# A change to a kernel

A Trainium2 kernel in Tile. Each change is traced through the code before it is run; then its result is given, and at the end why.

## The inputs

From the reference program:

~~~python
D_MODEL = 1024
BATCH = 1
SEQ = 512
DEPTH = 2
N_MIXERS = 2
N_GDN_LAYERS = (DEPTH + N_MIXERS - 1) // N_MIXERS
N_MLA_LAYERS = DEPTH // N_MIXERS
GDN_HEADS = 8
GDN_HEAD_DIM = 128
GDN_KEY_DIM = GDN_HEADS * GDN_HEAD_DIM
GDN_VALUE_DIM = GDN_HEADS * GDN_HEAD_DIM
GDN_CONV = 4
GDN_CHUNK = 64
GDN_IN = 2 * GDN_KEY_DIM + 2 * GDN_VALUE_DIM + 2 * GDN_HEADS
MLA_HEADS = 8
MLA_NOPE = 128
MLA_ROPE = 64
MLA_V = 128
MLA_Q_RANK = 384
MLA_KV_RANK = 256
MLA_IN = MLA_Q_RANK + MLA_KV_RANK + MLA_ROPE
ROPE_THETA = 10000.0
Q_BLOCK = 128
D_FF = ((8 * D_MODEL + 3 * 256 - 1) // (3 * 256)) * 256
N_MOD = 6
EPS = 1e-6
DEPTH_2 = 1
RET_HEADS = 4
RET_QK_DIM = 128
RET_V_DIM = 256
RET_CHUNK = 128
ATTN_Q_HEADS = 16
ATTN_KV_HEADS = 2
ATTN_HEAD_DIM = 64
WINDOW = 128
ATTN_BLOCK = 128
D_FF_2 = -(-8 * D_MODEL // (3 * 256)) * 256
RET_QK = RET_HEADS * RET_QK_DIM
RET_V = RET_HEADS * RET_V_DIM
ATTN_Q = ATTN_Q_HEADS * ATTN_HEAD_DIM
ATTN_KV = ATTN_KV_HEADS * ATTN_HEAD_DIM
def setup_inputs(seed=0):
    out = dict(first_inputs(seed))
    for name, value in second_inputs(seed + 1).items():
        if name != "x":
            out[name + "_2"] = value
    return out
def setup_inputs(seed=0):
    import zlib
    import numpy as np
    out = dict(_drawn_inputs(seed))
    spreads = {}
    factors = {'gdn_norm_g': 3.941,
     'mla_q_norm_g': 8.0,
     'mla_kv_norm_g': 7.739,
     'ln1_g_2': 3.765,
     'b_in_2': 2.796,
     'ret_norm_g_2': 8.0,
     'attn_sinks_2': 64.0,
     'ln2_g_2': 12.15,
     'lnf_g_2': 7.718}
    for name, (base, spread) in spreads.items():
        noise = np.random.default_rng([zlib.crc32(name.encode()), seed]).standard_normal(out[name].shape)
        drawn = base * np.exp(spread * noise) if base else spread * noise
        out[name] = __import__('jax').numpy.asarray(drawn.astype(out[name].dtype))
    for name, factor in factors.items():
        out[name] = (out[name] * factor).astype(out[name].dtype)
    return out
~~~

## The kernel

This version passes the check below. Parts that the changes do not touch are left out, as marked.

~~~python
import itertools
import math
from contextlib import ExitStack, nullcontext
import numpy as np
import concourse.bacc as bacc
import concourse.bass as bass
import concourse.tile as tile
from concourse import mybir
from concourse.bass_utils import run_bass_kernel_spmd
F32 = mybir.dt.float32
F32R = mybir.dt.float32r
I32 = mybir.dt.int32
# ... lines 13 to 16 left out
P = 128
T = 512
D = 1024
# ... lines 20 to 26 left out
def shape_constants():
# ... lines 28 to 33 left out
    for s in (32,):
        same = (i[:, None] // (2 * s)) == (i[None, :] // (2 * s))
        low = ((i[:, None] // s) % 2 == 1) & ((i[None, :] // s) % 2 == 0)
        sq.append((same & low) * 1.0)
# ... lines 38 to 93 left out
    def __init__(self, ap, lo=0, hi=None):
        self.ap, self.lo, self.hi = ap, lo, ap.shape[2] if hi is None else hi
# ... lines 96 to 106 left out
def mm3(nc, ps, whi, wlo, hhi, hlo, first, last):
    nc.tensor.matmul(ps, whi, hhi, start=first, stop=False)
    nc.tensor.matmul(ps, whi, hlo, start=False, stop=False)
    nc.tensor.matmul(ps, wlo, hhi, start=False, stop=last)
class Loom:
    def __init__(self):
        self.t = 0.0
    def run(self, chains, filler, side=None, every=4):
        at = {g: self.t for g in chains}
        count, tries = 0, 0
        while at:
            ready = [g for g in at if at[g] <= self.t]
            for g in ready:
# ... lines 120 to 127 left out
            if ready:
# ... lines 129 to 147 left out
class Norm:
    late = False
    def __init__(self, net, gain, shift=None, pre=None, fresh=None):
        self.net, self.gain, self.shift, self.pre = net, gain, shift, pre
        self.scales = [1.0] if pre is None else [1.0, pre]
        self.acc = [net.nm.tile([P, T], F32, name=f"acc{i}", bufs=1) for i in range(len(self.scales))]
        self.last = [None] * len(self.scales)
        self.h = ([], [])
    def add(self, n, half=None):
# ... lines 157 to 159 left out
        for i, s in enumerate(self.scales):
            sc = s if isinstance(s, float) else s[:, n:n + 1]
            if n == 0:
                nc.scalar.activation(self.acc[i][:, cols], x, AF.Square, scale=sc)
                continue
            sq = net.nm.tile([P, T], F32, name="sq", bufs=3)[:, cols]
            nc.scalar.activation(sq, x, AF.Square, scale=sc)
# ... lines 167 to 172 left out
        ps = net.s("ssps")
# ... lines 174 to 180 left out
    def steps(self, half):
# ... lines 182 to 184 left out
        ps = self.sums(half)
# ... lines 186 to 188 left out
        for k in range(KD):
# ... lines 190 to 195 left out
            t = net.nm.tile([P, T // 2], F32, name="nt", bufs=4)
            nc.vector.scalar_tensor_tensor(t, x, self.gain[:, k:k + 1], rb[0], op0=ALU.mult, op1=ALU.mult)
            if k % 2:
                nc.scalar.activation(t, t, AF.Identity, bias=self.shift[:, k:k + 1])
                net.split(hi, lo, t, pool=True)
# ... lines 201 to 216 left out
        out = []
        for r in rs:
            dg = net.nm.tile([P, 2, P], F32, name="dg")
            for c in range(2):
                nc.vector.tensor_scalar(dg[:, c, :], net.ident, r[:, c:c + 1], None, op0=ALU.mult)
            ps = net.s("bcps")
            nc.tensor.matmul(ps[:, 0:256], net.ones, dg.rearrange("p c t -> p (c t)"), start=True, stop=True)
            out.append((r, ps[:, 0:256]))
        return out
class LateNorm(Norm):
    late = True
    def __init__(self, net, gain, pre=None):
        super().__init__(net, gain, None, pre)
        self.row = net.nm.tile([P, T], F32, name="nrow", bufs=1)
        self.col = net.cst.tile([P, NC4], F32, name="ncol" if pre is None else "ncol2")
    def add(self, n, half=None):
        super().add(n, half)
        net, nc = self.net, self.net.nc
        cols = slice(0, T) if half is None else HALF[half]
        if len(self.h[0]) == n:
            hi, lo = net.hpair(n)
            self.h[0].append(hi)
            self.h[1].append(lo)
        x, g, hi, lo = net.xT[n][:, cols], self.gain[:, n:n + 1], self.h[0][n][:, cols], self.h[1][n][:, cols]
        nc.scalar.activation(hi, x, AF.Copy, scale=g)
        nc.vector.scalar_tensor_tensor(lo, x, g, hi.bitcast(F32), op0=ALU.mult, op1=ALU.subtract)
    def steps(self, half):
        net, nc = self.net, self.net.nc
        cols, ns = HALF[half], len(self.scales)
        ps = self.sums(half)
        yield 0.86 * ns, 6 if ns == 1 else 12
        out = self.rows(ps)
        nc.vector.tensor_copy(self.col[:, 2 * half:2 * half + 2], out[0][0])
        nc.scalar.copy(self.row[:, cols], out[0][1])
        yield 0.43 * ns, 0
        if self.pre is not None:
            for k in range(KD):
                x = net.xT[k][:, cols]
                nc.vector.scalar_tensor_tensor(x, x, self.pre[:, k:k + 1], out[1][1], op0=ALU.mult, op1=ALU.mult)
class Net:
    def __init__(self, tc, I, es):
        self.tc, self.nc, self.I, self.es = tc, tc.nc, I, es
        self.cst = self.pool("cst", 1, es)
        self.sm = self.pool("sm", 4, es)
        self.adp = self.pool("adp", 1, es)
        self.hp = self.pool("hp", 8, es)
        self.xp = self.pool("xp", KD, es)
        self.pp = self.pool("pp", 3, es, space=PSUM)
        self.sp = self.pool("sp", 5, es, space=PSUM)
        self.wide, self.turn, self.lopool, self.quick, self.behind = False, 0, False, False, None
        es.enter_context(tc.manual_schedule(engines={mybir.EngineType.PE}))
    def pool(self, name, bufs, es, **k):
        if k.get("space") is None:
            k["reuse_waits"] = "tile"
# ... lines 271 to 277 stand in the diff
                r = next(gen, END)
            if r is END:
                return
            yield r
    def x(self, name="x"):
        return self.xp.tile([P, T], F32, name=name, tag="x")
    def ps(self, name="ps"):
        if self.wide:
            return self.s(name)
        return self.bank(name)
    def bank(self, name):
        return self.pp.tile([P, T], F32, name=name, tag="pp")
    def s(self, name="sps"):
        self.turn += 1
        if self.wide and self.turn % 8 < 3:
            return self.bank(name)
        return self.sp.tile([P, T], F32, name=name, tag="sp")
    def constants(self):
        nc, I, cst = self.nc, self.I, self.cst
        self.ones = cst.tile([P, P + 232], F32, name="ones")[:, 0:P]
        nc.vector.memset(self.ones, 1.0)
        self.sq = cst.tile([P, 3, P], F32, name="c_sq")
        self.ident, self.triu, self.mneg_up = (self.sq[:, i, :] for i in range(3))
        col = cst.tile([P, 2], F32, name="c_col")
        nc.scalar.dma_start(col, I["c_col"])
        self.invf, self.ropesign = col[:, 0:1], col[:, 1:2]
    def W(self, name, layer=0):
        return Weight(self.I[name][layer])
    def start(self, pool, small, ab, specs):
        nc, I, sm = self.nc, self.I, self.sm
        xs, xt = [], []
        for k in range(0, KD, 2):
            xt.append(pool.tile([P, 2, T], F32, name="xt", bufs=4))
            nc.sync.dma_start(xt[-1], I["xT"][:, k:k + 2, :])
            xs.extend(xt[-1][:, i, :] for i in range(2))
        vec = self.cst.tile([P, NCOL], F32, name="columns")
        self.crow = self.cst.tile([P, D], F32, name="crow")
        nc.sync.dma_start(self.sq[:, 0, :], I["c_sq"][:, 0, :])
        nc.sync.dma_start(self.crow, I["c"].broadcast_to([P, D]))
        nc.sync.dma_start(vec, I["columns"])
        self.v, at = {}, 0
        for key, _, n in COLUMNS:
            self.v[key] = vec[:, at:at + n]
            at += n
        self.adab, self.bin = self.v["adab"], self.v["bin"]
        with self.tc.high_priority(offset=1000):
            acc = pool.tile([P, 2, T], F32, name="xacc")
            for k in range(NC4):
                sq = acc if k == 0 else pool.tile([P, 2, T], F32, name="xsq", bufs=3)
                if k < NC4 - 1:
                    nc.scalar.activation(sq, xt[k], AF.Square)
                else:
                    nc.vector.tensor_tensor(sq[:, 0, :], xt[k][:, 0, :], xt[k][:, 0, :], op=ALU.mult)
                    nc.scalar.activation(sq[:, 1, :], xt[k][:, 1, :], AF.Square)
# ... lines 332 to 345 left out
            for c in range(NC4):
                if c % 2:
                    lasta = nc.scalar.activation(dg[:, c, :], self.ident, AF.Copy, scale=rs[:, c:c + 1])
# ... lines 349 to 353 left out
            nc.scalar.copy(row, ps)
# ... lines 355 to 365 left out
        raw = self.cst.tile([P, 2, KD], F32, name="modraw")
        g = self.cst.tile([P, KD], F32, name="gm00")
        h, ws = ([], []), []
        nf = len(specs)
        order = ["w", 0, "w", 1, 2, "w", 3, "w", 4, 5, 6, 7]
        def load(k):
            ws.append([pool.tile([P, D], F32, name="adaw", bufs=8) for _ in range(2)])
            for v, t in enumerate(ws[-1]):
                nc.sync.dma_start(t, I["ada_w"][0, 8 * v + k])
        def reduce(k):
            for v, t in enumerate(ws[k]):
                nc.vector.tensor_tensor_reduce(t, t, self.crow, 1.0, 0.0, ALU.mult, ALU.add, raw[:, v, k:k + 1])
        def columns(k):
            nc.vector.tensor_tensor(self.mod[:, 0, 0:2, k], raw[:, :, k], self.adab[:, 0:16].rearrange("p (v k) -> p v k", v=2)[:, :, k], op=ALU.add)
# ... lines 380 to 382 left out
        def upper(k):
# ... lines 384 to 386 left out
            nc.scalar.activation(hi, xs[k], AF.Identity, scale=g[:, k:k + 1], bias=self.mod[:, 0, 0, k:k + 1])
            nc.scalar.activation(xs[k], xs[k], AF.Identity, scale=g[:, k:k + 1], bias=self.mod[:, 0, 0, k:k + 1])
        def lower(k):
            (nc.gpsimd if k in [1, 3, 5] else nc.vector).tensor_tensor(h[1][k], xs[k], h[0][k].bitcast(F32), op=ALU.subtract)
        with self.tc.manual_schedule(engines={mybir.EngineType.DVE, mybir.EngineType.Pool, mybir.EngineType.Activation}):
            big, self.wp = self.wp, small
            ah, al = self.panel(ab)
            self.wp = big
# ... lines 395 to 400 left out
                    mm3(nc, pss[i], wh[k], wl[k], h[0][k], h[1][k], k == 0, k == KD - 1)
                upto[i] = max(to, upto[i])
            for e in order:
                if e == "w":
                    self.lopool = len(wts) - 1 in [0, 1, 2]
                    wts.append(self.cols(*specs[len(wts) - 1]))
                    upto.append(0)
                    if len(h[0]) > 1:
                        products(len(wts) - 2, len(h[0]) - 1)
                    continue
                load(e)
                reduce(e)
                if e == 0:
                    normed(0)
                if e:
                    lower(e - 1)
                columns(e)
                if e + 1 < KD:
                    normed(e + 1)
                upper(e)
                for i in range(len(wts)):
                    products(i, e)
            lower(KD - 1)
            for i in range(len(wts)):
                products(i, KD)
        self.lopool = False
        nc.scalar.dma_start(self.sq[:, 1:3, :], I["c_sq"][:, 1:3, :])
        nc.vector.tensor_scalar(self.convh, self.convh, 0.5, None, op0=ALU.mult)
        return h, pss[0], pss[1:]
    def rsqrt(self, x, n, out=None, name="rs"):
        nc, sm = self.nc, self.sm
        y = out if out is not None else sm.tile([P, n], F32, name=name + "y")
        t = sm.tile([P, n], F32, name=name + "t", tag="rst")
        nc.vector.tensor_scalar(y.bitcast(I32), x.bitcast(I32), -0.5, float(0x5F3759DF), op0=ALU.mult, op1=ALU.add)
        for _ in range(3):
            nc.vector.scalar_tensor_tensor(t, y, -0.5, y, op0=ALU.mult, op1=ALU.mult)
            nc.vector.tensor_tensor(t, t, x, op=ALU.mult)
            nc.vector.scalar_tensor_tensor(y, t, 1.5, y, op0=ALU.add, op1=ALU.mult)
        return y
    def ada(self, layer, vecs):
        nc = self.nc
        while self.behind is None:
            yield
        for v in vecs:
            raw = self.sm.tile([P, KD], F32, name="adaraw", bufs=2)
            for k in range(KD):
                wt = self.adp.tile([P, D], F32, name="adaw", bufs=2)
                nc.sync.dma_start(wt, self.I["ada_w"][layer, 8 * v + k])
                yield
                with self.tc.issue_after(self.behind):
                    nc.vector.tensor_tensor_reduce(wt, wt, self.crow, 1.0, 0.0, ALU.mult, ALU.add, raw[:, k:k + 1])
            o = (layer * 6 + v) * KD
            nc.vector.tensor_tensor(self.mod[:, layer, v, :], raw, self.adab[:, o:o + KD], op=ALU.add)
# ... lines 454 to 459 stand in the diff
        assert kc * n <= 1024
        raw = self.wr.tile([P, kc, n], F32, name="wraw", tag="wraw", align_bytes=self.align)
        at = 0
        for w in ws:
            nc.sync.dma_start(raw[:, :, at:at + w.shape[2]], w)
            at += w.shape[2]
# ... lines 466 to 477 stand in the diff
        a, out = 0, ([], [])
        for m in range(-(-w.kn // step)):
            b = a + -(-(w.kn - a) // (-(-w.kn // step) - m))
            hi, lo = self.panel(w.tiles(a, b, c, n))
            out[0].extend(hi[:, i, :] for i in range(b - a))
            out[1].extend(lo[:, i, :] for i in range(b - a))
            a = b
        return out
    def proj(self, ps, wt, h, cols=slice(0, T), ks=None):
        n = len(wt[0])
        for k in range(n) if ks is None else ks:
            mm3(self.nc, ps[:, cols], wt[0][k], wt[1][k], h[0][k][:, cols], h[1][k][:, cols], k == 0, k == n - 1)
            yield
    def stream(self, specs):
        nxt = specs[0][0]()
        for i, (_, h, done, *when) in enumerate(specs):
            while when and not when[0]():
                yield None
            wt, ps = nxt, self.ps()
            n = len(wt[0])
            for k, _ in enumerate(h(ps, wt) if callable(h) else self.proj(ps, wt, h)):
                if k == min(1, n - 1) and i + 1 < len(specs):
                    nxt = specs[i + 1][0]()
                if k < n - 1:
                    yield Q3
            done(ps)
            yield Q3
    def w(self, a, c=0, n=P):
        return lambda: self.cols(a, c, n)
    def hpair(self, k):
        hi = self.hp.tile([P, T], F32R, name=f"hhi{k}", tag="hhi")
        lo = self.hp.tile([P, T], F32R, name=f"hlo{k}", tag="hlo")
        return hi, lo
    def gain(self, layer, i):
        g = self.cst.tile([P, KD], F32, name=f"gm{layer}{i}")
        self.nc.vector.scalar_tensor_tensor(g, self.mod[:, layer, 3 * i + 1, :], 1.0,
                                            self.v[("mix", "ffn")[i]][:, KD * layer:KD * (layer + 1)], op0=ALU.add, op1=ALU.mult)
        return g
    def add_to_x(self, n, ps, gate, cols=slice(0, T)):
        x = self.xT[n][:, cols]
        if gate is None:
            self.nc.vector.tensor_tensor(x, ps[:, cols], x, op=ALU.add)
        else:
            self.nc.vector.scalar_tensor_tensor(x, ps[:, cols], gate if isinstance(gate, float) else gate[:, n:n + 1], x, op0=ALU.mult, op1=ALU.add)
    def residual(self, w, h, gate, norm, firsts=(), side=lambda: None, pre=None, nh=4):
        pre, wt, fw = pre or {}, {}, []
        loom, done, ready = Loom(), {}, {}
        kn = w.kn
        last = list(range(KD - nh, KD))
        out = []
        def get(n):
            self.lopool, self.off = n >= 8, 16 if n >= KD - nh else 0
            if n < KD and n not in wt:
# ... lines 531 to 533 left out
            self.lopool, self.off = False, 0
        def products():
# ... lines 536 to 549 left out
            for half, cols in enumerate(HALF):
# ... lines 551 to 558 left out
                done[half] = loom.t + (3 if half else 1.2)
                if norm.late:
                    ready[half] = loom.t + 1.8
# ... lines 562 to 564 left out
            for half, cols in enumerate(HALF):
                while ready.get(half, 1e9) > loom.t:
# ... lines 567 to 571 left out
        def statistics(half):
            while done.get(half, 1e9) > loom.t:
                yield 0, 0.3
            yield from norm.steps(half)
            ready.setdefault(half, loom.t + 1.5)
        f = products()
        loom.run([self.first(statistics(0)), self.first(statistics(1))], f)
        loom.t += 10
# ... lines 580 to 584 left out
        ps = self.s(name)
        return [ps[:, 0:256], ps[:, 256:512]]
    def tr4(self, src):
        ps = self.s("trps")
# ... lines 589 to 591 left out
    def gdn_gates(self, pool, ps):
        nc, I = self.nc, self.I
        abT = self.g_gh("abT")[0:16, :]
        nc.vector.tensor_copy(abT, ps[0:16, :])
        ps = self.s("abps2")
# ... lines 597 to 618 left out
        nc.scalar.activation(beta, ab[:, :, 8:16], AF.Exp, scale=-1.0)
# ... lines 620 to 623 left out
        ps = self.s("gcps")
# ... lines 625 to 637 left out
    def gdn_conv(self, t1, ps, ch):
        nc = self.nc
        y, z = t1("cy"), t1("cz")
        if self.quick:
            ps, raw = t1("craw"), ps
            nc.scalar.copy(ps, raw)
        w = lambda i: self.convh[:, i, ch:ch + 1]
        nc.scalar.activation(y, ps, AF.Copy, scale=w(3))
        if ch >= 16:
            for i in (2, 1, 0):
                nc.vector.scalar_tensor_tensor(y[:, 3 - i:T], ps[:, 0:T - 3 + i], w(i), y[:, 3 - i:T], op0=ALU.mult, op1=ALU.add)
        else:
            nc.scalar.activation(z[:, 1:T], ps[:, 0:T - 1], AF.Copy, scale=w(2))
            nc.gpsimd.memset(z[:, 0:1], 0.0)
            nc.vector.scalar_tensor_tensor(y[:, 2:T], ps[:, 0:T - 2], w(1), y[:, 2:T], op0=ALU.mult, op1=ALU.add)
            nc.vector.scalar_tensor_tensor(z[:, 3:T], ps[:, 0:T - 3], w(0), z[:, 3:T], op0=ALU.mult, op1=ALU.add)
            nc.gpsimd.tensor_tensor(y, y, z, op=ALU.add)
        nc.scalar.activation(z, y, AF.Tanh)
        nc.vector.scalar_tensor_tensor(y, z, 1.0, y, op0=ALU.add, op1=ALU.mult)
        return y
    def gdn_keys(self, h, hl, q, k, lp, st):
# ... lines 659 to 673 left out
        junk = self.g_hd.tile([P, 2, T], mybir.dt.bfloat16, name="junk", tag="junk", bufs=1)
# ... lines 675 to 677 left out
        nc.scalar.copy(st.kraw, kps)
# ... lines 679 to 684 left out
        st.b = b = self.g_hd.tile([P, 4, NC4], F32, name="gb", bufs=8)
# ... lines 686 to 691 left out
        st.nt, st.at = self.g_gh("nt"), dm
# ... lines 693 to 704 left out
    def gdn_invert(self, n, lp, out):
# ... lines 706 to 709 left out
        xp = self.g_pr.tile([n, 1024], F32, name="xp")
# ... lines 711 to 713 left out
        for j in range(31):
# ... lines 715 to 717 left out
            for r, e in cut:
                a = e - r
                t = self.g_pr.tile([n, 160], F32, name="xt_", tag="xt_", bufs=2)[:, 0:a * m].rearrange("p (i m) -> p i m", i=a)
# ... lines 721 to 738 left out
    def gdn_head(self, h, st, v, sg, sc, scans, done):
        nc, sm = self.nc, self.sm
        t2 = self.g_t2
# ... lines 742 to 744 left out
        def scaled(out, ps, col):
            for c, cs in enumerate(CS):
                nc.scalar.activation(out[:, cs], ps[:, cs], AF.Copy, scale=col[:, c:c + 1])
# ... lines 748 to 768 left out
        up, low = slice(0, 64), slice(64, P)
        y2 = t2("iy")
        yps = self.s("yps")
        for cs in CS:
            nc.tensor.matmul(yps[low, cs][:, up], nt[up, cs][:, low], x[up, cs][:, up], start=True, stop=True)
        nc.vector.tensor_copy(v4(y2)[low, :, up], v4(yps)[low, :, up])
        yield 0.5, 1.2
        p2 = self.s("p2")
        for cs in CS:
            nc.tensor.matmul(p2[up, cs][:, up], y2[low, cs][:, up], xt[low, cs][:, low], start=True, stop=True)
        nc.vector.tensor_tensor(v4(xt)[up, :, low], v4(p2)[up, :, up], v4(xt)[up, :, low], op=ALU.add)
# ... lines 780 to 783 left out
        for cs in CS[1:]:
            nc.tensor.matmul(wps[:, cs], kg[:, cs], xt[:, cs], start=True, stop=True)
        u, wt = vt, kg
        scaled(u, ups, b[:, 0, :])
        nc.scalar.copy(wt[:, P:T], wps[:, P:T])
        yield 1.5, 1
        while self.scans >= scans():
            yield 0, Q3
        self.scans += 1
        ops = self.s("o_ps")
        S = None
        for c, cs in enumerate(CS):
            vn = u[:, cs]
            if c:
                nc.tensor.matmul(sc[:, 0:P], wt[:, cs], S, start=True, stop=True)
                vn = self.g_hd.tile([P, P], F32, name="vn", bufs=LANES)
                nc.vector.scalar_tensor_tensor(vn, sc, b[:, 1, c:c + 1], u[:, cs], op0=ALU.mult, op1=ALU.add)
                nc.tensor.matmul(ops[:, cs], st.qd[:, cs], S, start=True, stop=False)
                yield 0.43, 0.9
            if c < 3:
                nc.tensor.matmul(sc, kd[:, cs], vn, start=True, stop=True)
                S2 = self.g_hd.tile([P, P], F32, name="S", bufs=LANES + 1)
                if c:
                    nc.vector.scalar_tensor_tensor(S2, S, gl[:, c:c + 1], sc, op0=ALU.mult, op1=ALU.add)
                else:
                    nc.vector.tensor_copy(S2, sc)
                S = S2
            nc.tensor.matmul(ops[:, cs], st.at[:, cs], vn, start=c == 0, stop=True)
            yield 0.43, 0.6
        m = sm.tile([P, NC4], F32, name="gos")
        junk = self.g_hd.tile([P, 2, T], mybir.dt.bfloat16, name="junk2", tag="junk", bufs=1)
        for c, cs in enumerate(CS):
            nc.scalar.activation(junk[:, 0, cs], ops[:, cs], AF.Square, accum_out=m[:, c:c + 1])
        nc.vector.scalar_tensor_tensor(m, m, 1.0 / 128, b[:, 3, :], op0=ALU.mult, op1=ALU.add)
        rs = self.rsqrt(m, NC4, name="gor")
        ot = u
        scaled(ot, ops, rs)
        yield 0, 10
        otp = self.tr4(ot)
        o = self.g_gh("of")
        nc.vector.scalar_tensor_tensor(o, otp, self.g_gh_, sg, op0=ALU.mult, op1=ALU.mult)
        self.scans -= 1
        yield 0.43, 0
        done(o)
    def gdn(self):
        nc, I = self.nc, self.I
        w = self.W("gdn_w_in")
        R = dict(side="right")
        tile_ = lambda pool, tag: lambda name: pool.tile([P, T], F32, name=name, tag=tag)
        with ExitStack() as es, ExitStack() as e2, ExitStack() as e3:
            self.weights(es, 2, **R)
            wg = self.wr, self.wp
            with self.tc.tile_pool(name="start", bufs=1, **R) as sp:
# ... lines 837 to 844 stand in the diff
            self.g_gh = tile_(gh, "gh")
            self.lev = g1.tile([P, 2 * P + 24], F32, name="lev")[:, 0:P]
            nc.scalar.dma_start(self.lev, I["c_sq"][:, 4, :])
            self.g_gh_ = g1.tile([P, 1], F32, name="gh_")
            nc.vector.tensor_scalar(self.g_gh_, self.v["gdn"], 0.5, None, op0=ALU.mult)
            got, ready, sts, of, lps, inv = {}, {}, {}, {}, {}, {0: [], 1: []}
            loom = Loom()
            gates = self.gdn_gates(g1, abps)
            keyed, cut = [0], (0, H1)
# ... lines 854 to 869 stand in the diff
                when = lambda: keyed[0] >= i - 2
                return [(self.w(w, P * i), h, conv(("q", i), self.g_t1, i), when),
                        (self.w(w, 1024 + P * i), h, conv(("k", i), self.g_t1, 8 + i), when)]
            def vg(i):
                when = lambda: len(of) >= i - 6
                return [(self.w(w, 2048 + P * i), h, conv(("v", i), self.g_t2, 16 + i), when),
                        (self.w(w, 3072 + P * i), h, gate(i), when)]
            next(gates)
            with self.tc.issue_after(self.g_last.ins):
                for i, ps in enumerate(pss):
                    (qk(0) + qk(1))[i][2](ps)
            order = [(qk, i) for i in range(2, H1)] + [(vg, i) for i in range(H1)]
            F = self.stream([t for make, i in order for t in make(i)])
            side = self.ada(0, (2, 3, 4))
            until = lambda *keys: all(ready.get(k, 1e9) <= loom.t for k in keys)
            def keys():
                yield 0, 7
                yield from self.first(gates, 300)
                for i in range(H1):
                    while not until(("q", i), ("k", i)):
                        yield 0, Q3
                    g = group(i)
                    if i in cut:
                        lps[g] = gdr.tile([16 * (cut[g + 1] - i), 32, 32], F32, name=f"lp{g}")
                    sts[i] = Ctx()
                    yield from self.gdn_keys(i, i - cut[g], got.pop(("q", i)), got.pop(("k", i)), lps[g], sts[i])
                    keyed[0] = i + 1
                    if i >= 2:
                        sts[i].away = gdr.tile([P, 2, T], F32, name="away", bufs=6)
                        for j, t in enumerate((sts[i].kraw, sts[i].qd)):
                            nc.sync.dma_start(sts[i].away[:, j, :], t)
            def invert():
                for g in range(len(cut) - 1):
                    while keyed[0] < cut[g + 1]:
                        yield 0, Q3
                    yield 0, 2
                    self.quick = True
                    yield 0, 4
                    yield from self.gdn_invert(16 * (cut[g + 1] - cut[g]), lps[g], inv[g])
                    self.quick = False
                    ready["inv", g] = loom.t + 10
            def heads(first):
                def fetch(i):
                    self.gdn_fetch(i - cut[group(i)], sts[i], inv[group(i)])
                    if i >= 2:
                        sts[i].kraw, sts[i].qd = self.g_gh("kraw"), self.g_gh("qd")
                        for j, t in enumerate((sts[i].kraw, sts[i].qd)):
                            nc.sync.dma_start(t, sts[i].away[:, j, :])
                    ready["x", i] = loom.t + 6
                while todo:
                    i = todo.pop(0)
                    while not until(("g", i), ("v", i), ("inv", group(i))):
                        yield 0, Q3
                    if ("x", i) not in ready:
# ... lines 924 to 928 left out
                    for n, r in enumerate(self.gdn_head(i, sts[i], got.pop(("v", i)), got.pop(("g", i)), scb[0][:, CS[first]], scans, lambda o: split(i, o))):
                        yield r
                        if n == 11 and todo and ("x", todo[0]) not in ready:
# ... lines 932 to 941 left out
            def split(i, o):
                hi, lo = (gh.tile([P, T], F32R, name=x, tag="gh") for x in ("ohi", "olo"))
                self.split(hi, lo, o)
                oh[i], of[i], ready["o", i] = (hi, lo), True, loom.t + 2
# ... lines 946 to 951 left out
            def spare(n):
                wt = ([], [])
                for j in range(2):
                    raw = self.g_t2("oraw").rearrange("p (k n) -> p k n", k=4)
                    nc.sync.dma_start(raw, wo.tiles(4 * j, 4 * j + 4, n * P, P)[0])
                    hi, lo = (self.g_t2(x).bitcast(F32R).rearrange("p (k n) -> p k n", k=4) for x in ("owh", "owl"))
                    self.split(hi, lo, raw)
# ... lines 959 to 961 left out
            def tail():
# ... lines 963 to 967 left out
                for k in range(KD):
                    while not until(("o", k)):
# ... lines 970 to 977 left out
                        elif self.xT[0] is None and all(("x", i) in ready for i in range(H1)):
# ... lines 979 to 988 left out
            loom.run([self.first(heads(i), 100) for i in range(LANES)] + [self.first(keys(), 600), self.first(invert(), 100)], fill, side, 2)
            loom.t += 100
# ... lines 991 to 994 left out
            self.nm = self.pool("nm", 2, self.es)
            self.weights(self.es, 4)
# ... lines 997 to 1004 left out
    def ffn_firsts(self, l):
        wg, wu, _ = self.ffn_weights(l)
        return [self.w(wg), self.w(wu), self.w(wg, P), self.w(wu, P)]
    def pair_weights(self, w1, w2, c, pool, out):
# ... lines 1009 to 1011 left out
        g, u = (self.wr.tile([P, KD, P], F32, name="wraw", tag="wraw") for _ in range(2))
# ... lines 1013 to 1015 left out
        for s, w, t in ((b, w2, b), (a, w1, a)):
            nc.gpsimd.dma_start(u[:, s], half(w, t), accum_op=ALU.add)
        def unit(raw):
            hl = [self.wp.tile([P, 1088], F32R, name=x, tag=x)[:, 16:1040].rearrange("p (k n) -> p k n", k=KD) for x in ("whi", "wlo")]
            self.split(*hl, raw)
# ... lines 1021 to 1023 left out
        add = lambda o, x, y: nc.vector.tensor_tensor(o, x, y, op=ALU.add)
# ... lines 1025 to 1027 left out
        raw = pool.tile([P, KD // 2, P], F32, name="uraw")
        nc.sync.dma_start(raw, half(w2, b))
# ... lines 1030 to 1032 left out
        self.split(*hl, raw)
        out.append(hl)
        yield
    def token_sums(self, before, pool, out):
        nc = self.nc
        lo, hi = HALF
        for j in range(KD // 2):
            x = []
            for k in (j, j + KD // 2):
                x.append(self.nm.tile([P, T], F32, name="sq", bufs=3))
                if before.late:
                    nc.scalar.activation(x[-1], self.xT[k], AF.Copy, scale=before.gain[:, k:k + 1])
# ... lines 1045 to 1052 left out
            for i, y in enumerate(x):
                self.split(*(a.rearrange("p i t -> p (i t)")[:, T * i:T * (i + 1)] for a in (th, tl)), y)
            out.append((th, tl))
            yield
    def ffn(self, l, before, first, gate, norm, firsts, side=None):
        nc, h = self.nc, before.h
        wg, wu, wd = self.ffn_weights(l)
        with ExitStack() as es:
            fa, ft, fs, fu = self.pool("ffa", 8, es), self.pool("fft", 4, es), self.pool("ffs", 2, es), self.pool("ffu", 1, es)
            sg, fo, sums = {}, {}, []
# ... lines 1063 to 1069 left out
            def upper(ar, a):
                ah, al = fa.tile([P, T], F32R, name="ah"), fa.tile([P, T], F32R, name="al")
                self.split(ah, al, ar)
                a[0].append(ah)
                a[1].append(al)
            def gate_done(c):
                def done(ps):
                    fo[c] = fs.tile([P, 2, T], F32, name="fo")
                    sg[c] = fo[c][:, 0, :]
                    if before.late:
                        nc.vector.tensor_tensor(sg[c], ps, before.row, op=ALU.mult)
                        gated(sg[c])
                    else:
                        nc.scalar.activation(sg[c], ps, AF.Silu)
                return done
            def up_done(c, a):
                def done(ps):
                    ar = fo.pop(c)[:, 1, :]
                    self.behind = nc.vector.tensor_tensor(ar, ps, sg.pop(c), op=ALU.mult).ins
# ... lines 1089 to 1106 left out
            def two(c, a):
# ... lines 1108 to 1112 left out
                def run():
# ... lines 1114 to 1120 left out
                    sg, ar = fo[:, 0, :], fo[:, 1, :]
# ... lines 1122 to 1124 left out
                    p1 = self.nm.tile([P, T // 2], F32, name="nt", bufs=4)
                    nc.scalar.copy(p1, p15[:, lo])
# ... lines 1127 to 1133 left out
                    x = self.nm.tile([P, T // 2], F32, name="nt", bufs=4)
# ... lines 1135 to 1137 left out
                    if before.late:
                        nc.vector.tensor_tensor(sg, sg, before.row, op=ALU.mult)
                    gated(sg)
                    products(p4, lo, u[3], 0, S(2))
                    tt(ar[:, lo], p4[:, lo], ar[:, lo])
                    self.behind = nc.vector.scalar_tensor_tensor(ar, ar, -1.0, sg, op0=ALU.mult, op1=ALU.mult).ins
                    upper(ar, a)
                    yield False
                return lambda: self.pair_weights(wg, wu, c * P, fu, u), run
            todo, (make, paired) = [], self.paired(l)
            for g, (lo, hi) in enumerate(FGROUPS):
                a = ([], [])
                for c in range(lo, hi):
# ... lines 1151 to 1155 left out
                    else:
                        todo += [one(wg, c, h, gate_done(c)), one(wu, c, h, up_done(c, a))]
# ... lines 1158 to 1171 left out
            if side is not None:
                drain(side)
                self.rope_tables(lambda name: self.nm.tile([P, T], F32, name=name, tag="sq", bufs=3))
# ... lines 1175 to 1178 left out
    def rope_tables(self, t):
        nc, I = self.nc, self.I
        tab = self.adp.tile([P, 2, T], F32, name="tab", tag="adaw", bufs=2)
# ... lines 1182 to 1220 left out
    def latent_norm(self, xs, gain, width, out):
        nc, sm = self.nc, self.sm
        n = len(xs)
        sq = [self.nm.tile([P, T], F32, name="sq", bufs=3) for _ in xs]
# ... lines 1225 to 1227 left out
        ps = self.s("lnps")
# ... lines 1229 to 1236 left out
        dg = self.nm.tile([P, NC4, P], F32, name="ldg", bufs=1)
# ... lines 1238 to 1243 left out
        for k, x in enumerate(xs):
            nc.vector.scalar_tensor_tensor(x, x, gain[:, k:k + 1], rb, op0=ALU.mult, op1=ALU.mult)
            self.split(out[0][k], out[1][k], x)
    def mla(self, h, first, gate, norm, firsts):
        nc, I, sm = self.nc, self.I, self.sm
        scale = 192.0 ** -0.5
        with ExitStack() as es:
            mp = self.pool("mla", 37, es)
            t = lambda name: mp.tile([P, T], F32, name=name, tag="m")
            tr = lambda name: mp.tile([P, T], F32R, name=name, tag="m")
            mask = self.pool("mmask", 1, es).tile([P, T], F32, name="mask")
            dgs = self.pool("mdg", 4, es)
            nc.gpsimd.memset(mask[:, 0:384], 0.0)
            nc.scalar.dma_start(mask[:, 384:512], I["c_sq"][:, 3, :])
            loom, ready = Loom(), {}
            until = lambda *keys: all(ready.get(k, 1e9) <= loom.t for k in keys)
            cq, ckv, hkv, hq = [], [t("ckv"), t("ckv")], ([tr("kvh"), tr("kvh")], [tr("kvl"), tr("kvl")]), ([], [])
            for c, ps in zip(ckv, first):
                nc.scalar.copy(c, ps)
            kr = t("kr")
            nc.scalar.copy(kr, first[2])
            self.rotate(t, kr, 32, self.cos, self.sin)
            def latent(ps):
                cq.append(t("cq"))
                nc.scalar.copy(cq[-1], ps)
                if len(cq) == 3:
                    ready["cq"] = loom.t + 1
            def norms():
                yield from self.latent_norm(ckv, self.v["mkv"], 256, hkv)
                ready["hkv"] = loom.t + 2
# ... lines 1274 to 1280 left out
                ready["hq"] = loom.t + 1
# ... lines 1282 to 1284 left out
            def keys_values(p):
# ... lines 1286 to 1288 left out
                for j in range(2):
# ... lines 1290 to 1294 left out
                    nc.scalar.copy(kn[2 * p + j], ps)
# ... lines 1296 to 1306 left out
            def queries(p):
                wn = self.panel(self.W("mla_w_uqn").tiles(0, 3, 256 * p, 256))
                wr = self.panel(self.W("mla_w_uqr").tiles(0, 3, P * p, P))
                while not until("hq"):
                    yield None
                for j in (2, 0, 1):
                    ps = self.ps()
                    hl = wr if j == 2 else [a[:, :, P * j:P * (j + 1)] for a in wn]
# ... lines 1315 to 1318 left out
                    nc.scalar.copy(q, ps)
# ... lines 1320 to 1324 left out
                ready["q", p] = loom.t + (1 if p else 7)
# ... lines 1326 to 1338 left out
            def attend():
                while units:
# ... lines 1341 to 1351 left out
                    for j in two:
                        ps, m, e = pss[j], sm.tile([P, 4], F32, name="mm", bufs=8), t("me")
                        nc.vector.tensor_tensor_reduce(e[:, 0:nk], ps[:, 0:nk], mask[:, T - nk:T], 1.0, NEG, ALU.add, ALU.max, m[:, 0:1])
                        nc.vector.tensor_scalar(m[:, 1:2], m[:, 0:1], -scale, None, op0=ALU.mult)
                        nc.scalar.activation(e[:, 0:nk], e[:, 0:nk], AF.Exp, bias=m[:, 1:2], scale=scale, accum_out=m[:, 2:3])
# ... lines 1357 to 1361 left out
                    for j, tp in zip(two, self.two(qi, "mtp")):
# ... lines 1363 to 1365 left out
                        ((nc.scalar.copy, nc.vector.tensor_copy)[j])(pts[j][:, 0:nk], tp[:, 0:nk])
                    yield 0.214 * (qi + 1), 1.2
                    for j in two:
# ... lines 1369 to 1375 left out
                        if left[hh] == 0:
                            oh[hh] = tr("oh"), tr("ol")
                            self.split(*oh[hh], opsum[hh])
# ... lines 1379 to 1381 left out
            loom.run([self.first(norms(), 300)] + [self.first(attend(), 300) for _ in range(2)], f)
            loom.t += 100
# ... lines 1384 to 1391 left out
    def ret_head(self, hh, t, c, q, k, v, sg, bank, done):
# ... lines 1393 to 1395 left out
        nc.scalar.activation(kd, kt, AF.Copy, scale=c.kdec[:, hh:hh + 1])
# ... lines 1397 to 1432 left out
        for i in range(NC4):
            half = slice(256 * (i % 2), 256 * (i % 2) + 256)
            o, y = ops[i // 2][:, half], yn[i // 2][:, half]
            if i % 2:
                nc.scalar.activation(y, o, AF.Identity, scale=rs[:, i:i + 1], bias=var[:, 1, i:i + 1])
# ... lines 1438 to 1440 left out
        for j in range(2):
# ... lines 1442 to 1446 left out
            nc.vector.scalar_tensor_tensor(sg[j], tp, c.rgh[:, f:f + 1], sg[j], op0=ALU.mult, op1=ALU.mult)
            done(sg[j])
            yield 0.43, 0
    def swa_tile(self, i, t, c, q, bank, done):
# ... lines 1451 to 1454 left out
        for u in range(2):
# ... lines 1456 to 1461 left out
            st = sm.tile([P, 4, 2, 2], F32, name="sst", bufs=6)
            m, nm, su, es = (st[:, a, :, :] for a in range(4))
# ... lines 1464 to 1469 left out
            for e in range(2):
                for x, a, z in at:
                    nc.scalar.activation(ex[e][:, a:z], ex[e][:, a:z], AF.Exp, bias=nm[:, e, x:x + 1], scale=0.125, accum_out=su[:, e, x:x + 1])
            nc.vector.tensor_tensor(es, sink, nm, op=ALU.add)
            nc.scalar.activation(es, es, AF.Exp)
            nc.vector.tensor_tensor(su, su, es, op=ALU.add)
            rs = su
            nc.vector.reciprocal(rs, su)
            for e in range(2):
                for x, a, z in at:
                    if e:
                        nc.vector.tensor_scalar(ex[e][:, a:z], ex[e][:, a:z], rs[:, e, x:x + 1], None, op0=ALU.mult)
                    else:
                        nc.scalar.activation(ex[e][:, a:z], ex[e][:, a:z], AF.Copy, scale=rs[:, e, x:x + 1])
            yield 0.0017 * sum(2 * (z - a) for _, a, z in at) / 2, 10
            pt = []
            for e in range(2):
# ... lines 1487 to 1492 left out
                (nc.vector.tensor_copy if e else nc.scalar.copy)(pt[e][:, a:T], tp[:, a:T])
            yield 0.107 * (8 if u else 6), 1.5
            for x, a, z in at:
                b = 2 * u + x
                for y in range(a, z, P):
                    kc = b + 1 - (z - y) // P
                    for e in range(2):
                        nc.tensor.matmul(o[rows[e], CS[b]], c.vt[:, kc * P + 64 * g:kc * P + 64 * g + 64], pt[e][:, y:y + P],
# ... lines 1501 to 1503 left out
    def block2(self, before, first, norm, firsts):
        nc, I, sm, h = self.nc, self.I, self.sm, before.h
        w = self.W("w_in_2")
        with ExitStack() as es:
            mp = self.pool("b2", 35, es)
            t = lambda name: mp.tile([P, T], F32, name=name, tag="m")
            tr = lambda name: mp.tile([P, T], F32R, name=name, tag="m")
            b1 = self.pool("b2c", 1, es)
            c = Ctx()
            c.S = self.pool("b2s", 4, es)
            away = self.pool("b2d", 1, es, space=bass.MemoryType.DRAM).tile([P, KD, T], F32, name="away")
# ... lines 1515 to 1519 left out
            for i in range(2):
                x = self.adp.tile([P, 2, T], F32, name="tab", tag="adaw", bufs=2)
# ... lines 1522 to 1538 left out
            loom, got, ready = Loom(), {}, {}
            until = lambda *keys: all(ready.get(k, 1e9) <= loom.t for k in keys)
            oa, ob, raw = ([], []), ([None] * KD, [None] * KD), {}
# ... lines 1542 to 1547 left out
            def rot(key, b, half):
                def done(ps):
                    o = 0 if half == 64 else 2
                    got[key], ready[key] = self.rotate(t, biased("rx", ps, b), half, tab[o], tab[o + 1]), loom.t + 15
                return done
            def silu(hh, j):
                def done(ps):
# ... lines 1555 to 1557 left out
                    nc.scalar.activation(s, y, AF.Tanh, scale=0.5)
                    nc.vector.scalar_tensor_tensor(s, s, 1.0, y, op0=ALU.add, op1=ALU.mult)
                    got["g", hh, j], ready["g", hh, j] = s, loom.t + 2
                return done
            def values(hh):
                wt = []
                def weights():
                    if not wt:
                        self.off = 48
                        wt.append(self.cols(w, 1024 + 256 * hh, 256))
                        self.off = 0
# ... lines 1569 to 1578 left out
                def done(g):
                    def run(ps):
# ... lines 1581 to 1585 left out
                        got["v", hh, g], ready["v", hh, g] = x, loom.t + 1.5
                    return run
                return [(weights, products(g), done(g)) for g in range(2)]
            def gate(key, b):
                def done(ps):
                    th[key] = t("gth")
                    nc.vector.tensor_tensor(th[key], ps, before.row, op=ALU.mult)
                    nc.scalar.activation(th[key], th[key], AF.Tanh, bias=binh[:, b:b + 1], scale=0.5)
                return (self.w(w, b * P), h, done)
            def branch_a(n):
                def done(ps):
                    mg[n] = self.x("mg")
                    nc.vector.scalar_tensor_tensor(mg[n], th.pop(("a", n)), 1.0, ps, op0=ALU.add, op1=ALU.mult)
                    if n == KD - 1:
                        del oa[0][:], oa[1][:]
                        for i in list(raw):
                            halves(i, raw.pop(i))
                return (self.w(self.W("w_ret_out_2"), n * P), oa, done, lambda: len(oa[0]) == KD)
            mh = ([], [])
            def branch_b(n):
                def done(ps):
# ... lines 1607 to 1610 left out
                    self.split(hi, lo, x)
# ... lines 1612 to 1616 left out
            def halves(i, x):
                ob[0][i], ob[1][i] = tr("obh"), tr("obl")
                self.split(ob[0][i], ob[1][i], x)
            def swa_out(i):
                def done(ps):
                    if oa[0]:
                        raw[i] = t("sof")
                        nc.scalar.copy(raw[i], ps)
# ... lines 1625 to 1627 left out
            def ret_out(x):
                a, b = tr("oah"), tr("oal")
                self.split(a, b, x)
# ... lines 1631 to 1638 left out
            def vals(ps):
                x = biased("sv", ps, 33)
                ready["sv"] = loom.t + 1
                got["sv"] = x
# ... lines 1643 to 1666 left out
            def chain(bank):
                while heads:
# ... lines 1669 to 1671 left out
                    yield from self.ret_head(hh, t, c, got.pop(("q", hh)), got.pop(("k", hh)), [got.pop(("v", hh, g)) for g in range(2)],
                                             [got.pop(("g", hh, j)) for j in range(2)], bank, ret_out)
                while tiles:
# ... lines 1675 to 1677 left out
                    if "sv" in got:
                        vps = self.tr4(got.pop("sv"))
# ... lines 1680 to 1682 left out
                    yield from self.swa_tile(i, t, c, got.pop(("sq", i)), bank, swa_out(i))
            self.wide = False
            loom.run([self.first(chain(bank), 200) for bank in (self.bank, self.s)], f)
            loom.t += 100
# ... lines 1687 to 1694 left out
class Finish(Norm):
    def __init__(self, net, out):
        super().__init__(net, net.v["lnf"])
        self.out = out
        self.dg = net.adp.tile([P, KD, P], F32, name="lnfd", tag="adaw", bufs=2)
        for k in range(KD):
            net.nc.gpsimd.tensor_scalar(self.dg[:, k, :], net.ident, self.gain[:, k:k + 1], None, op0=ALU.mult)
    def steps(self, half):
        net, nc = self.net, self.net.nc
        tile_ = lambda: net.hp.tile([P, 2, T // 2], F32, name="fo", tag="hhi")
        if half == 0:
# ... lines 1706 to 1708 left out
            row = net.nm.tile([P, T // 2], F32, name="nt", bufs=4)
            nc.scalar.copy(row, ps)
            yield 0.43, 0
            out = self.out[0].rearrange("(p a) (b t) -> p (a b) t", p=P, t=T // 2)
            for k in range(KD):
                if k % 2 == 0:
                    o = tile_()
                nc.scalar.activation(o[:, k % 2, :], net.xT[k][:, HALF[0]], AF.Copy, scale=self.gain[:, k:k + 1])
# ... lines 1717 to 1733 left out
        for c in range(2):
            for g in range(2):
# ... lines 1736 to 1738 left out
                else:
                    nc.scalar.activation(o, pss[g, c], AF.Copy, scale=rs[:, c:c + 1])
                (nc.sync if g else nc.scalar).dma_start(self.out[1, CS[c], T * g:T * (g + 1)], o)
        yield 2.6, 0
def build(tc, I, out):
    with ExitStack() as es:
        n = Net(tc, I, es)
# ... lines 1746 to 1755 left out
    arrays, I = {}, {}
    for name, a in {**laid_out(inputs), **shape_constants()}.items():
        arrays[f"in_{name}_dram"] = a
        I[name] = nc.dram_tensor(f"in_{name}_dram", a.shape, mybir.dt.from_np(a.dtype), kind="ExternalInput").ap()
# ... lines 1760 to 1764 left out
~~~

## The check

Each version is built for the chip and then run in the instruction-level simulator with its race detector on. The run must end, and the outputs must be finite and agree with the reference within bounds. A version can fail by a data race, a semaphore race, a deadlock, NaN or inf, wrong values, a read of memory that it has not written, or a refusal by the build. The simulator fills memory that was never written with NaN and refuses most reads of bytes that still belong to an earlier tile. Tile gives a tile its slot at its first write; tiles of one tag take their slots in the order in which the code first writes them, while other ready work may be reordered; a deadlock over slots is found when the kernel is built.

## Change 1, to the kernel above

~~~diff
--- before.py
+++ after.py
@@ -271,7 +271,7 @@
         return es.enter_context(self.tc.tile_pool(name=name, bufs=bufs, **k))
     def weights(self, es, n, **k):
         self.wr, self.wp = self.pool("wr", 2 if k else 5, es, **k), self.pool("wp", n, es, **k)
-        self.align, self.off = 512 if k else None, 0
+        self.align, self.off, self.low = 512 if k else None, 0, {}
     def first(self, gen, offset=300):
         while True:
             with self.tc.high_priority(offset=offset):
@@ -454,6 +454,8 @@
     def split(self, dst_hi, dst_lo, raw, pool=False):
         self.nc.scalar.copy(dst_hi, raw)
         (self.nc.gpsimd if pool else self.nc.vector).tensor_tensor(dst_lo, raw, dst_hi.bitcast(F32), op=ALU.subtract)
+    def ahead(self):
+        return self.tc.high_priority(offset=1000) if self.quick else nullcontext()
     def panel(self, ws):
         nc = self.nc
         kc, n = ws[0].shape[1], sum(w.shape[2] for w in ws)
@@ -466,12 +468,17 @@
         if self.align is None:
             hi, lo = (self.wp.tile([P, 1088], F32R, name=x, tag=x)[:, self.off:self.off + kc * n].rearrange("p (k n) -> p k n", k=kc) for x in ("whi", "wlo"))
         else:
-            hi, lo = (self.wp.tile([P, kc, n], F32R, name=x, tag=x) for x in ("whi", "wlo"))
+            hi, lo = (self.wp.tile([P, kc, n], F32R, name=x, tag=x, **k) for x, k in (("whi", {}), ("wlo", self.low)))
         parts = 2 if kc > 1 else 1
         cut = [kc * i // parts for i in range(parts + 1)]
         for a, b in zip(cut, cut[1:]):
-            with self.tc.high_priority(offset=1000) if self.quick else nullcontext():
-                self.split(hi[:, a:b, :], lo[:, a:b, :], raw[:, a:b, :], pool=self.lopool)
+            with self.ahead():
+                if self.quick:
+                    nc.scalar.copy(hi[:, a:b, :], raw[:, a:b, :])
+                    nc.scalar.activation(lo[:, a:b, :], raw[:, a:b, :], AF.Copy, scale=-1.0)
+                    nc.gpsimd.dma_start(lo[:, a:b, :], ws[0][:, a:b, :], accum_op=ALU.add)
+                else:
+                    self.split(hi[:, a:b, :], lo[:, a:b, :], raw[:, a:b, :], pool=self.lopool)
         return hi, lo
     def cols(self, w, c=0, n=P):
         step = 1024 // n
@@ -837,8 +844,8 @@
                 with self.tc.tile_pool(name="startw", bufs=4, **R) as self.wp, self.tc.tile_pool(name="startab", bufs=1, **R) as small:
                     h, abps, pss = self.start(sp, small, self.W("gdn_w_ab").tiles(0, KD, 0, 16),
                                               [(w, c) for c in (0, 1024, P, 1024 + P, 2 * P, 1024 + 2 * P)[:4]])
-            self.wr, self.wp = wg
-            gh, g1 = self.pool("gh", 25, es, **R), self.pool("gd1", 1, es, **R)
+            (self.wr, self.wp), self.low = wg, dict(bufs=3)
+            gh, g1 = self.pool("gh", 24, es, **R), self.pool("gd1", 1, es, **R)
             self.g_t1 = self.g_t2 = tile_(self.pool("gt", 23, e2, **R), "gt")
             self.g_hd, self.g_pr = self.pool("ghd", 2, e2, **R), self.pool("gpr", 1, e3, **R)
             self.g_dr = gdr = self.pool("gdr", 2, es, space=bass.MemoryType.DRAM)
@@ -854,16 +861,18 @@
             group = lambda i: int(i >= cut[1])
             def conv(key, t, ch):
                 def done(ps):
-                    got[key], ready[key] = self.gdn_conv(t, ps, ch), loom.t + 8
+                    with self.ahead():
+                        got[key], ready[key] = self.gdn_conv(t, ps, ch), loom.t + 8
                 return done
             def gate(i):
                 def done(ps):
                     sg = self.g_t2("sg")
-                    if self.quick:
-                        ps, raw = self.g_t2("graw"), ps
-                        nc.scalar.copy(ps, raw)
-                    nc.scalar.activation(sg, ps, AF.Tanh, scale=0.5)
-                    nc.vector.scalar_tensor_tensor(sg, sg, 1.0, ps, op0=ALU.add, op1=ALU.mult)
+                    with self.ahead():
+                        if self.quick:
+                            ps, raw = self.g_t2("graw"), ps
+                            nc.scalar.copy(ps, raw)
+                        nc.scalar.activation(sg, ps, AF.Tanh, scale=0.5)
+                        nc.vector.scalar_tensor_tensor(sg, sg, 1.0, ps, op0=ALU.add, op1=ALU.mult)
                     got["g", i], ready["g", i] = sg, loom.t + 3
                 return done
             def qk(i):
~~~

### Trace

**1. The diff, hunk by hunk.**
- `weights`: adds `self.low = {}`.
- `ahead()`: new helper giving `high_priority(offset=1000)` while `self.quick`, else `nullcontext()`.
- `panel`, aligned branch: tag `wlo` takes `**self.low`; `whi` is unchanged.
- `panel`, quick branch: ACT copies `raw` to `hi`; ACT writes `-raw` into `lo`; a gpsimd DMA adds `ws[0][:, a:b, :]` from DRAM into `lo`.
- `gdn`: `self.low = dict(bufs=3)` after the start phase; `gh` goes from 25 slots to 24.
- `conv.done` and `gate.done`: the same instructions under `ahead()`.

**2. `low` and the tag `wlo`.** `weights(es, 2, **R)` sets `{}` before `start` calls `panel`, so the name exists at its first read. During `start`, `self.wp` is `startw` (bufs 4) or `startab`, with no override. Then `(self.wr, self.wp), self.low = wg, dict(bufs=3)` restores the gdn pool. Could that pool have seen `wlo` with two slots first? `with self.tc.tile_pool(name="startw", ...) as self.wp` replaced it before `start` ran, so its first `wlo` tile comes with 3. Later `self.weights(self.es, 4)` resets `low`, and the `align is None` branch ignores it anyway. In the generator, `k` is local to the expression and hides nothing.

**3. Bytes.** One gdn panel has `kc = 8`, `n = 128`: 8·128·4 = 4096 B per partition. One more `wlo` slot adds 4096 B; one `gh` slot fewer gives back 512·4 = 2048 B. The net is +2048 B on the right side. Several pool sizes and their users are left out, so no total can be formed.

**4. Can 24 `gh` slots deadlock?** The question is the number of tiles alive in code order.
- Per head, the printed lines put `kraw`, `qd`, `nt` and `at` in play. Heads 0 and 1 keep all four; for `i >= 2`, `kraw` and `qd` are copied to `away` and come back through `self.g_gh("kraw")`, `self.g_gh("qd")`.
- Last key trip, head 7: 8·2 (`nt`, `at`) + 2·2 (heads 0, 1) + 2 (`kraw`, `qd` of head 7) = 22.
- Scan of heads 0, 1 and 2, taking three lanes (the `LANES` line is left out): 16 + 6 = 22. The prefetch at `n == 11` adds 2, giving 24. All lanes test the same `todo[0]`, so only one head is fetched ahead.
- Head 0 ends: `of`, `ohi`, `olo` need three slots, but `st.at`, `st.qd`, `nt` and `kraw` had their last printed reads earlier. 24 − 4 + 3 = 23.
- Middle trip, d heads done: 2d for `ohi`/`olo` plus 2(8−d) is 16; three lanes of `kraw`/`qd` add 6, and one prefetch 2: 24 again. Last trip: no prefetch, so fewer.

On these counts 24 suffices. Temporaries inside the unseen part of `gdn_keys` cannot be counted.

**5. Arithmetic of the quick split.** Old: `lo = raw - hi`, with `hi` the value rounded to F32R. New: `nc.scalar.activation(lo, raw, AF.Copy, scale=-1.0)` also writes F32R. The product by −1 is exact, and a rounding symmetric in sign leaves exactly `-hi`. The DMA adds the fp32 weight: `-hi + raw`, the same residue. Does the DMA source equal `raw`? `raw` is filled by `dma_start(raw[:, :, at:at + w.shape[2]], w)` over `ws`. With one entry, `ws[0][:, a:b, :]` has the bytes and shape [128, 4, 128] of `raw[:, a:b, :]`. The body of `tiles` is left out; `wo.tiles(...)[0]` in `spare` fills a whole 128-column panel from one entry, which fits. The weights are inputs that no printed line writes.

**6. Is the DMA legal?** Source F32, destination F32R, with accumulate. The Trainium skill's DMA page ties both accumulate and cast to SWDGE, and says that an F32R destination always casts; issuing from `nc.gpsimd` meets both. `pair_weights` already has `accum_op=ALU.add` on gpsimd, but into F32. The page does not say whether the cast comes before the add. If it did, `round(raw) - hi` would be 0 and the low part lost, leaving weights at F32R precision. This stays open as a value risk. A sum formed in fp32 and then rounded gives the old `lo`.

**7. Order on `lo`.** ACT writes `lo[:, 0:4]`, the DMA reads and rewrites it, and the matmuls in `mm3` read it. The DMA page warns that nothing holds the bytes between an accumulate's read and its write, so every neighbour must be ordered by semaphore. All three accesses go through one tracked tile, so Tile emits ACT→DMA and DMA→PE waits. The second part covers `4:8`, disjoint bytes, so its accumulate cannot overtake the first on shared data. Slot reuse: the fourth panel's ACT write of `lo` waits for the first panel's last accessor, the PE. No gap is visible.

**8. Engine rules of the new lines.** ACT reads SBUF fp32 and writes SBUF; `scale=-1.0` is an immediate. No PSUM operand reaches gpsimd. Each descriptor moves 512 B or more where the DRAM rows are contiguous, and 128 partitions × 4 rows is a small count. DVE 2-port work can delay descriptor generation but cannot block it for ever.

**9. `ahead()` around `done`.** In `gate`, `ps, raw = self.g_t2("graw"), ps` is unchanged; `ps` is the parameter, assigned inside a `with`, which opens no scope. Could the priority take a `gt` slot out of turn and strand an older tile? Tiles of one tag are first written in code order, and `gt` keeps 23 slots with the same sequence of `cy`, `cz`, `craw`, `sg`, `graw`. Priority only chooses among ready instructions, so data dependences survive. PE remains in manual order. While `quick` is false, the context is null.

**10. Does `quick` leak?** `invert` sets it only around `gdn_invert` and then clears it. The aligned pool is in use throughout, and `spare` calls `self.split` directly.

**11. Weighing.** No certain fault appears. The riskiest new access is the accumulating DMA into the F32R `lo`. It is ordered by tile tracking and made legal by `nc.gpsimd.dma_start(..., accum_op=ALU.add)`. What remains is first a refusal by the build (2 KiB more space, or accumulate combined with a cast), then a lost residue, then a `gh` deadlock from unseen temporaries. The forecast is a pass.

Verdict before the run: it passes the check (chance of passing: 69 in 100).

### Result

The version passed the check.

## Why change 1 passed

A near version deadlocked:

~~~text
DeadlockException: Deadlock detected!
Tile ix_2874 (needed by I-2876, InstMemset from kernel.py::742) is waiting for a slot of tag 'x' of pool 'xp' (bufs=8); all of that tag's slots are held by ix_2371, ix_2383, ix_2395, ix_2744, ixt_2372, ixt_2384, ixt_2396, ixt_2745.
Tile wlo_324 (needed by I-326, InstTensorTensor from kernel.py::456) is waiting for a slot of tag 'wlo' (without tag= or offset=, a tile's tag is its name) of pool 'startw' (bufs=3); all of that tag's slots are held by wlo_208, wlo_230, wlo_284.
[cut]
~~~

From that version to this one:

~~~diff
--- before.py
+++ after.py
@@ -272,5 +272,5 @@
     def weights(self, es, n, **k):
         self.wr, self.wp = self.pool("wr", 2 if k else 5, es, **k), self.pool("wp", n, es, **k)
-        self.align, self.off, self.low = 512 if k else None, 0, dict(bufs=3) if k else {}
+        self.align, self.off, self.low = 512 if k else None, 0, {}
     def first(self, gen, offset=300):
         while True:
@@ -845,5 +845,5 @@
                     h, abps, pss = self.start(sp, small, self.W("gdn_w_ab").tiles(0, KD, 0, 16),
                                               [(w, c) for c in (0, 1024, P, 1024 + P, 2 * P, 1024 + 2 * P)[:4]])
-            self.wr, self.wp = wg
+            (self.wr, self.wp), self.low = wg, dict(bufs=3)
             gh, g1 = self.pool("gh", 24, es, **R), self.pool("gd1", 1, es, **R)
             self.g_t1 = self.g_t2 = tile_(self.pool("gt", 23, e2, **R), "gt")
~~~

Most at risk was the start phase. `specs` is cut by `[:4]` and `order` holds four `"w"` entries, so four weight panels are made, and each is read by `products` until `k == KD - 1`. All four `wlo` tiles are therefore alive together and need four slots. In this version `weights` sets `self.low` to `{}`, so `wlo` takes the pool's `bufs=4`. `(self.wr, self.wp), self.low = wg, dict(bufs=3)` comes only after `start` has returned.

The near version set `dict(bufs=3) if k else {}` in `weights`, before `start`. Its message shows `wlo_324` waiting in pool 'startw' (bufs=3), held by `wlo_208`, `wlo_230`, `wlo_284`: a fourth panel against three. The waiting InstTensorTensor, from line 456, is the subtraction in `split`. DVE, Pool and Activation are under `manual_schedule` there, so later `lower` steps likely sit behind it. The first three panels need those steps for their last products, so none is released. The `xp` wait is likely a consequence.

The deciding rule is slots against live tiles; it comes from the code and the message. The deadlock is found at build, so nothing reached a chip.

The trace in hindsight. The forecast was right. Step 2 decided it: during `start`, "`self.wp` is `startw` (bufs 4) or `startab`, with no override". It checked the name and the slot number but never counted the four panels that fill those slots, so the real risk was closed without its reason.

Step 4 rests on left-out lines: the origin of `dm`, which becomes `st.at`, the temporaries in `gdn_keys`, and `LANES`. Step 5 relies on the unseen `tiles`.

The pass settles, for the check, the `gh` deadlock doubt, the space doubt of step 3 and the build refusal feared in step 11. The result is within bounds, but whether the accumulate rounds before adding is not settled on the chip; not run there.

To carry over. When a per-tag `bufs` override is stored on an object that several pools read, list every pool that allocates the tag while it is set, and count the tiles alive together in each, above all where engines are in manual order.
